# A change to a kernel

A Trainium2 kernel in Tile for eight cores. Each change is traced through the code before it is run; then its result is given, and at the end why.

## The inputs

From the reference program:

~~~python
D_MODEL = 1024
BATCH = 1
SEQ = 1024
DEPTH = 1
D_MIX = D_MODEL
M_HEADS = 4
M_DH = 96
M_W = M_HEADS * M_DH
M_CHUNK = 64
M_CONV = 4
A_HEADS = 6
A_KV = 2
A_DH = 64
A_W = A_HEADS * A_DH
A_KVW = A_KV * A_DH
WINDOW = 128
S_HEADS = 4
S_DH = 64
S_W = S_HEADS * S_DH
S_BLOCK = 128
EPS = 1e-6
SPLITS = (M_W, M_W, M_HEADS, M_HEADS, M_W,
          A_W, A_KVW, A_KVW, A_W,
          S_W, S_W, S_W, S_W)
N_IN = int(sum(SPLITS))
OFFSETS = tuple(int(o) for o in np.cumsum(SPLITS)[:-1])
kernel_name = "hymba_style_mlstm_swa_stickbreak"
_drawn_inputs = setup_float32
def setup_float32(seed: int = 0) -> dict:
    key = jax.random.key(0)
    ks = jax.random.split(key, 20)
    nrm = jax.random.normal
    f32 = jnp.float32
    d = D_MODEL
    return {
        "x": nrm(ks[0], (BATCH, SEQ, d), f32),
        "c": nrm(ks[1], (BATCH, d), f32),
        "w_mod": nrm(ks[2], (DEPTH, d, 3 * d), f32) * (0.5 * d ** -0.5),
        "b_mod": nrm(ks[3], (DEPTH, 3 * d), f32) * 0.02,
        "g_pre": 1.0 + 0.05 * nrm(ks[4], (DEPTH, d), f32),
        "g_post": 1.0 + 0.05 * nrm(ks[5], (DEPTH, d), f32),
        "w_in": nrm(ks[6], (DEPTH, d, N_IN), f32) * d ** -0.5,
        "m_conv_w": nrm(ks[7], (DEPTH, M_CONV, M_W), f32) * M_CONV ** -0.5,
        "m_conv_b": nrm(ks[8], (DEPTH, M_W), f32) * 0.02,
        "m_wq": nrm(ks[9], (DEPTH, M_HEADS, M_DH, M_DH), f32) * M_DH ** -0.5,
        "m_wk": nrm(ks[10], (DEPTH, M_HEADS, M_DH, M_DH), f32) * M_DH ** -0.5,
        "m_b_i": nrm(ks[11], (DEPTH, M_HEADS), f32) * 0.1,
        "m_b_f": 3.0 + 0.5 * nrm(ks[12], (DEPTH, M_HEADS), f32),
        "m_norm_g": 1.0 + 0.05 * nrm(ks[13], (DEPTH, M_W), f32),
        "m_skip": 1.0 + 0.05 * nrm(ks[14], (DEPTH, M_W), f32),
        "a_sinks": nrm(ks[15], (DEPTH, A_HEADS), f32) * 0.5,
        "w_out": nrm(ks[16], (DEPTH, D_MIX, d), f32) * D_MIX ** -0.5,
    }
def setup_float32(seed=0):
    import zlib
    import numpy as np
    out = dict(_drawn_inputs(seed))
    spreads = {}
    factors = {'g_post': 3.543,
     'm_conv_b': 7.75,
     'm_b_i': 200.0,
     'm_norm_g': 5.603,
     'm_skip': 8.0,
     'a_sinks': 140.601}
    for name, (base, spread) in spreads.items():
        noise = np.random.default_rng([zlib.crc32(name.encode()), seed]).standard_normal(out[name].shape)
        drawn = base * np.exp(spread * noise) if base else spread * noise
        out[name] = __import__('jax').numpy.asarray(drawn.astype(out[name].dtype))
    for name, factor in factors.items():
        out[name] = (out[name] * factor).astype(out[name].dtype)
    return out
def setup_inputs():
    return {k: jnp.asarray(v).astype(jnp.bfloat16) for k, v in setup_float32(0).items()}
~~~

## The kernel

This version passes the check below.

~~~python
import numpy as np
import ml_dtypes
import concourse.bass as bass
from concourse import mybir
from concourse.libnrt import PhysicalAddress, logical_to_physical_core_id
from concourse.kernels.custom_comms.operand import get_peer_info
BF = mybir.dt.bfloat16
F32 = mybir.dt.float32
ALU = mybir.AluOpType
ACTF = mybir.ActivationFunctionType
AX = mybir.AxisListType
CORES = ("core_a", "core_b", "hbm")
GROUPS = [list(range(8))]
EPS = 1e-6
SLOPES = [2.0 ** (-8.0 * (n + 1) / 6.0) for n in range(6)]
O_MU, O_MV, O_MI, O_MZ = 0, 384, 768, 776
O_AQ, O_AK, O_AV, O_AZ = 1160, 1544, 1672, 1800
O_SQ, O_SK, O_SV, O_SZ = 2184, 2440, 2696, 2952
def input_shard_spec():
    return {
        "w_mod": (None, None, CORES),
        "b_mod": (None, CORES),
    }
def _peer(arm, r):
    logical = arm.logical - arm.logical % 8 + r
    d = PhysicalAddress.from_phys(logical_to_physical_core_id(logical, arm.node_id_4), node_id=arm.node_id_4)
    mask = get_peer_info(arm.pa, d).peer_dma_mask
    return d, mask, bin(mask).count("1")
def _tables():
    p = np.arange(128)
    tok = 2 * (p % 64) + p // 64
    ident = np.eye(128, dtype=np.float32)
    perm = np.zeros((128, 128), np.float32)
    perm[p, tok] = 1.0
    trin = -(tok[:, None] >= tok[None, :]).astype(np.float32)
    negones = -np.ones((128, 128), np.float32)
    bfc = np.concatenate([ident, trin, negones], axis=1).astype(ml_dtypes.bfloat16)
    smask = np.zeros((2, 128, 4, 128), np.float32)
    mmask = np.zeros((2, 128, 2, 128), np.float32)
    for h in range(2):
        t = 2 * p + h
        for b in range(2):
            s = 128 * b + tok
            smask[h, :, 1 - b] = np.where(s[:, None] < t[None, :], 0.0, -30000.0)
            mmask[h, :, b] = np.where(s[:, None] <= t[None, :], 0.0, -1e30)
        smask[h, :, 2] = smask[h, :, 0]
    f8 = np.ones((8, 144), np.float32)
    f8[:, 0:8] = np.eye(8)
    f8[:, 8:16] = np.triu(np.ones((8, 8)), 1)
    s2 = np.concatenate([tok, tok + 128])
    rel = (128 + tok[:, None] - s2[None, :]).astype(np.float32)
    ok = (rel >= 0) & (rel < 128)
    relt = np.zeros((2, 128, 256), np.float32)
    relt[0] = np.where(ok & (s2[None, :] >= 128), rel, 1e30)
    relt[1] = np.where(ok, rel, 1e30)
    flg = np.zeros((2, 128, 1), np.float32)
    flg[1] = 1.0
    return dict(
        bfc=bfc, perm=perm, f8=f8,
        smask=smask.reshape(2, 128, 512).astype(ml_dtypes.bfloat16),
        mmask=mmask.reshape(2, 128, 256).astype(ml_dtypes.bfloat16),
        relt=relt.astype(ml_dtypes.bfloat16), flg=flg,
    )
def kernel(tc, ins, outs):
    nc = tc.nc
    V, A, P, T, SP = nc.vector, nc.scalar, nc.gpsimd, nc.tensor, nc.sync
    out = outs[0]
    tabs = {k: nc.inline_tensor(v, name="tab_" + k) for k, v in _tables().items()}
    pid = nc.partition_id()
    h = nc.snap(pid % 2, min_val=0, max_val=1)
    prv = nc.snap((pid + 7) % 8, min_val=0, max_val=7)
    nz = nc.snap((pid + 7) // 8, min_val=0, max_val=1)
    with tc.sbuf_pool(name="sb", bufs=1) as sb, tc.psum_pool(name="ps", bufs=1) as pp:
        def tile(shape, dt, name, bufs=1, tag=None):
            return sb.tile(shape, dt, name=name, tag=tag or name, bufs=bufs)
        cnt = [0]
        def pst(shape, dt=F32, tag="mm", bufs=None):
            cnt[0] += 1
            return pp.tile(shape, dt, name=f"{tag}{cnt[0]}", tag=tag, bufs=bufs or {"mm": 3, "x": 2, "acc": 1}[tag])
        def after(b, a):
            b, a = getattr(b, "ins", b), getattr(a, "ins", a)
            tc.add_manual_dep(b, a.name, mybir.DependencyInfo(mybir.DependencyClass.NoSync, mybir.DependencyReason.DATA), reason="order")
            return b
        ms = tc.manual_schedule()
        ms.__enter__()
        zer = tile([128, 128], BF, "zer")
        zer5 = tile([128, 512], BF, "zer5")
        V.memset(zer5[:], 0.0)
        V.memset(zer[:], 0.0)
        xb2 = tile([128, 2, 1024], BF, "xb2")
        rowsA = tile([11, 128], BF, "rowsA")
        rowsG = tile([8, 128], BF, "rowsG")
        r8 = lambda ap: ap.rearrange("o (j p) -> (o j) p", p=128)
        ccol = tile([128, 8], BF, "ccol")
        wm = tile([128, 8, 384], BF, "wm")
        wmv = ins["w_mod"][0].rearrange("(p k) c -> p k c", k=8)
        bfc = tile([128, 384], BF, "bfc")
        ident, trin, negones = bfc[:, 0:128], bfc[:, 128:256], bfc[:, 256:384]
        A.dma_start(out=ccol[:], in_=ins["c"].rearrange("o (p k) -> (o p) k", k=8))
        A.dma_start(out=wm[:, 0:4], in_=wmv[:, 0:4])
        A.dma_start(out=wm[:, 4:8], in_=wmv[:, 4:8])
        A.preload_act_table_set("silu_and_others")
        P.dma_start(out=rowsA[8:11], in_=r8(ins["b_mod"]))
        P.dma_start(out=rowsA[0:8], in_=r8(ins["g_pre"]))
        rowsB = tile([28, 96], BF, "rowsB")
        P.dma_start(out=rowsB[0:16], in_=ins["m_conv_w"][0].rearrange("k (g c) -> (k g) c", c=96))
        P.dma_start(out=rowsB[16:20], in_=ins["m_conv_b"].rearrange("o (g c) -> (o g) c", c=96))
        P.dma_start(out=rowsB[20:24], in_=ins["m_norm_g"].rearrange("o (g c) -> (o g) c", c=96))
        P.dma_start(out=rowsB[24:28], in_=ins["m_skip"].rearrange("o (g c) -> (o g) c", c=96))
        P.dma_start(out=rowsG[:], in_=r8(ins["g_post"]))
        wi = ins["w_in"][0].rearrange("(k p) c -> p k c", p=128)
        bulk = []
        def bulk_dma(o, i):
            size = 2 if o.dtype == BF else 4
            for n_ in o.shape:
                size *= n_
            d = SP.dma_start(out=o, in_=i)
            ahead = 0
            for d0, s0 in reversed(bulk):
                if ahead >= 680000:
                    tc.add_manual_dep(d.ins, d0.ins.name, mybir.DependencyInfo(mybir.DependencyClass.Sync, mybir.DependencyReason.DATA), reason="bulk depth")
                    break
                ahead += s0
            bulk.append((d, size))
        def xload(b, who):
            xv = ins["x"][0, bass.ds(who * 128, 128)].rearrange("(t h) d -> h t d", h=2)
            for hh in range(2):
                bulk_dma(xb2[64 * hh:64 * hh + 64, b], xv[hh])
        xload(1, pid)
        bulk_dma(bfc[:], tabs["bfc"][:, :])
        xload(0, prv)
        def wload(name, c0, n, parts=2, tag=None):
            w = tile([128, 8, n], BF, name, tag=tag)
            st = 8 // parts
            for a in range(parts):
                bulk_dma(w[:, st * a:st * a + st], wi[:, st * a:st * a + st, c0:c0 + n])
            return w
        bif = tile([128, 2, 4], BF, "bif")
        P.dma_start(out=bif[:, 0], in_=ins["m_b_i"][0:1, :].partition_broadcast(128).rearrange("p o f -> p (o f)"))
        P.dma_start(out=bif[:, 1], in_=ins["m_b_f"][0:1, :].partition_broadcast(128).rearrange("p o f -> p (o f)"))
        wG = wload("wG", O_MI, 8, 1)
        wS = wload("wS", O_SQ, 512, 8)
        flg = tile([128, 1], F32, "flg")
        bulk_dma(flg[:], tabs["flg"][bass.ds(nz, 1)].rearrange("o p c -> (o p) c"))
        f8 = tile([8, 144], F32, "f8")
        bulk_dma(f8[:], tabs["f8"][:, :])
        ident8, stril8, ones8 = f8[:, 0:8], f8[:, 8:16], f8[:, 16:144]
        erow = f8[:, 16:144]
        perm = tile([128, 128], F32, "perm")
        bulk_dma(perm[:], tabs["perm"][:, :])
        wMu = wload("wMu", O_MU, 384, 4)
        smask = tile([128, 4, 128], BF, "smask")
        bulk_dma(smask[:], tabs["smask"][bass.ds(h, 1)].rearrange("o p (b t) -> (o p) b t", b=4))
        wSv = wload("wSv", O_SV, 256, 2)
        wqk = tile([96, 2, 4, 96], BF, "wqk")
        bulk_dma(wqk[:, 0], ins["m_wq"][0].rearrange("g d e -> d g e"))
        bulk_dma(wqk[:, 1], ins["m_wk"][0].rearrange("g d e -> d g e"))
        wMv = wload("wMn", O_MV, 384, 4)
        mmask = tile([128, 2, 128], BF, "mmask")
        bulk_dma(mmask[:], tabs["mmask"][bass.ds(h, 1)].rearrange("o p (b t) -> (o p) b t", b=2))
        wA = wload("wA", O_AQ, 640, 4)
        relt = tile([128, 256], BF, "relt")
        bulk_dma(relt[:], tabs["relt"][bass.ds(nz, 1)].rearrange("o p c -> (o p) c"))
        snk = tile([128, 6], BF, "snk")
        bulk_dma(snk[:], ins["a_sinks"][0:1, :].partition_broadcast(128).rearrange("p o f -> p (o f)"))
        wZm = wload("wZm", O_MZ, 384, 4)
        wZs = wload("wZs", O_SZ, 256, 2)
        wZa = wload("wZa", O_AZ, 384, 4, "wMn")
        wo = ins["w_out"][0]
        wo_as = tile([128, 5, 1024], BF, "wo_as")
        wo_m = tile([96, 4, 1024], BF, "wo_m")
        wov = wo[384:1024].rearrange("(b p) d -> p b d", p=128)
        wov2 = wo[0:384].rearrange("(g p) d -> p g d", p=96)
        for gg in range(0, 4, 2):
            bulk_dma(wo_m[:, gg:gg + 2], wov2[:, gg:gg + 2])
        for b in range(0, 5, 2):
            bulk_dma(wo_as[:, b:min(b + 2, 5)], wov[:, b:min(b + 2, 5)])
        epsc = tile([128, 1], F32, "epsc")
        V.memset(epsc[:], EPS)
        onesr = tile([128, 128], F32, "onesr")
        V.memset(onesr[:], 1.0)
        onesb = tile([128, 128], BF, "onesb")
        V.memset(onesb[:], 1.0)
        vMs = tile([128, 8, 97], BF, "vMs")
        V.memset(vMs[:, :, 96:97], 1.0)
        moda = tile([128, 8, 3], F32, "moda")
        gMs, gMr = [tile([128, 8, 2], F32, n) for n in ("gMs", "gMr")]
        qkMs, qkMr = [tile([96, 8, 192], BF, n) for n in ("qkMs", "qkMr")]
        vMr = tile([128, 8, 97], BF, "vMr")
        qkSs, qkSr = [tile([64, 8, 192], BF, n) for n in ("qkSs", "qkSr")]
        vSs, vSr = [tile([128, 8, 64], BF, n) for n in ("vSs", "vSr")]
        ymS, ymr = [tile([96, 8, 64], BF, n) for n in ("ymS", "ymr")]
        ysS, ysr = [tile([128, 8, 64], BF, n) for n in ("ysS", "ysr")]
        shared = [moda, gMr, qkMr, vMr, qkSr, vSr, ymr, ysr]
        cc_ctx = tc.collective(replica_groups=GROUPS, shared_outs=[s_[:] for s_ in shared], sems=8)
        cc = cc_ctx.__enter__()
        def coll(k, out_ap, in_ap, **pat):
            inc = cc.remote_dma_broadcast_einops(out_ap, in_ap, remote_sem=cc.sems[k], **pat)
            trig = cc.last_trigger
            cc.wait_inc(cc.sems[k], inc, acquire=[out_ap])
            return trig
        A2A = dict(rearrange="R p S f -> S p R f")
        def keep_warm(n):
            warm = pst([128, 512], tag="acc")
            for _ in range(n):
                T.matmul(warm[:], zer[:], zer5[:], start=True, stop=True, skip_group_check=True)
        keep_warm(8)
        A.activation(ccol[:], ccol[:], ACTF.Silu)
        A.preload_act_table_set("natural_log_exp_and_others")
        mps = pst([128, 3])
        for i in range(3):
            for k in range(8):
                T.matmul(mps[:, i:i + 1], wm[:, k, 128 * i:128 * (i + 1)], ccol[:, k:k + 1], start=(k == 0), stop=(k == 7))
        tps = pst([128, 11], BF)
        T.transpose(tps[:], rowsA[:], ident[0:11, 0:11])
        colA = tile([128, 11], BF, "colA")
        V.tensor_copy(colA[:], tps[:])
        junk = tile([128, 1024], BF, "junk")
        ssx = tile([128, 2], F32, "ssx")
        rx = tile([128, 2], F32, "rx")
        xn = tile([128, 2, 1024], BF, "xn")
        xps = [pst([128, 2, 8, 128], BF, tag="x") for _ in range(2)]
        KD = 5
        modm = tile([128, 3], F32, "modm")
        hT = tile([128, 8, 2, 128], BF, "hT")
        gs = tile([128, 8], F32, "gs")
        modf = moda[:].rearrange("p r f -> p (r f)")
        def norm1(b):
            A.activation(junk[:], xb2[:, b], ACTF.Square, accum_out=ssx[:, b:b + 1])
            A.activation(rx[:, b:b + 1], ssx[:, b:b + 1], ACTF.Ln, bias=epsc[:], scale=1.0 / 1024)
            A.activation(rx[:, b:b + 1], rx[:, b:b + 1], ACTF.Exp, scale=-0.5)
        def norm2(b):
            V.tensor_scalar(xn[:, b], xb2[:, b], rx[:, b:b + 1], None, ALU.mult)
        def norm3(b, tiles):
            for k in range(8):
                T.transpose(tiles[k], xn[:, b, 128 * k:128 * (k + 1)], ident)
        def modulate(b, tiles, ks, act):
            for k in ks:
                if act:
                    A.activation(hT[:, k, b], tiles[k], ACTF.Identity, bias=modf[:, k:k + 1], scale=gs[:, k:k + 1])
                else:
                    V.tensor_scalar(hT[:, k, b], tiles[k], gs[:, k:k + 1], modf[:, k:k + 1], ALU.mult, ALU.add)
        V.tensor_tensor(modm[:], mps[:], colA[:, 8:11], ALU.add)
        norm1(1)
        tpb = pst([96, 28], BF)
        T.transpose(tpb[:], rowsB[:], ident[0:28, 0:28])
        colB = tile([96, 28], F32, "colB")
        V.tensor_copy(colB[:], tpb[:])
        tpg = pst([128, 8], BF)
        T.transpose(tpg[:], rowsG[:], ident[0:8, 0:8])
        colG = tile([128, 8], BF, "colG")
        V.tensor_copy(colG[:], tpg[:])
        keep_warm(5)
        cdiag = tile([96, 4, 4, 96], BF, "cdiag")
        cw = colB[:, 0:16].rearrange("p (k g) -> p g k", k=4)
        def cdiags(gg):
            P.tensor_tensor(cdiag[:, gg], ident[0:96, 0:96].unsqueeze(1).to_broadcast([96, 4, 96]), cw[:, gg].unsqueeze(2).to_broadcast([96, 4, 96]), ALU.mult)
        tl = [[xps[k // KD][:, 1 - b, k % KD] for k in range(8)] for b in range(2)]
        coll(0, moda[:], modm[:], repeat="R p f -> S p R f")
        V.tensor_scalar(xn[:, 1], xb2[:, 1], rx[:, 1:2], None, ALU.mult)
        norm3(1, tl[1])
        norm1(0)
        cdiags(0)
        keep_warm(5)
        V.scalar_tensor_tensor(gs[:], modf[:, 8:16], 1.0, colA[:, 0:8], ALU.add, ALU.mult)
        modulate(1, tl[1], range(0, KD), False)
        modulate(1, tl[1], range(KD, 8), True)
        def proj(ps, lhs, rhs):
            for k in range(8):
                T.matmul(ps, lhs(k), rhs(k), start=(k == 0), stop=(k == 7))
        own = lambda k: hT[:, k, 1]
        both = lambda k: hT[:, k].rearrange("p b t -> p (b t)")
        gh = lambda ap: ap.rearrange("p (g h) f -> p g h f", h=2)
        S = {}
        hU = tile([128, 8, 2, 66], BF, "hU")
        def prev_t():
            norm3(0, tl[0])
        def g_proj():
            psg = pst([128, 8])
            proj(psg[:], own, lambda k: wG[:, k])
            gsrc = psg[:].rearrange("p (q g) -> p g q", q=2).unsqueeze(2).to_broadcast([128, 4, 2, 2])
            bsrc = bif[:].rearrange("p q g -> p g q").unsqueeze(2).to_broadcast([128, 4, 2, 2])
            V.tensor_tensor(gh(gMs[:]), gsrc, bsrc, ALU.add)
            coll(1, gMr[:], gMs[:], **A2A)
        def mv_proj():
            S["n"] = psn = pst([128, 384])
            proj(psn[:], own, lambda k: wMv[:, k])
        def mv_evict():
            A.copy(gh(vMs[:])[:, :, 0, 0:96], S["n"][:].rearrange("p (g w) -> p g w", g=4))
        def hu_own():
            V.tensor_copy(hU[:, :, :, 2:66], hT[:, :, 1].rearrange("p k (q t) -> p k q t", q=2))
        def prev_d():
            modulate(0, tl[0], range(0, KD), False)
        def prev_a():
            modulate(0, tl[0], range(KD, 8), True)
        def hu_halo():
            V.tensor_scalar(hU[:, :, :, 0:2], hT[:, :, 0].rearrange("p k (q t) -> p k q t", q=2)[:, :, :, 62:64], flg[:], None, ALU.mult)
        qkv = qkSs[:].rearrange("p (b e h) f -> p b e h f", e=2, h=2)
        def sq_proj():
            S["sq"] = psq_ = pst([128, 2, 128])
            for b in range(2):
                proj(psq_[:, b], lambda k: wS[:, k, 128 * b:128 * b + 128], own)
        def sk_proj():
            S["sk"] = psk_ = pst([128, 2, 128])
            for b in range(2):
                proj(psk_[:, b], lambda k: wS[:, k, 256 + 128 * b:256 + 128 * b + 128], own)
        def sq_evict():
            for e in range(2):
                rows = slice(64 * e, 64 * e + 64)
                A.copy(qkv[:, :, e, :, 128:192], S["sq"][rows].rearrange("p b (h t) -> p b h t", h=2))
        def sk_evict():
            for e in range(2):
                rows = slice(64 * e, 64 * e + 64)
                V.tensor_scalar(qkv[:, :, e, 0, 0:128], S["sk"][rows], 0.125, None, ALU.mult)
            V.tensor_copy(gh(qkSs[:])[:, :, 1, 0:128], gh(qkSs[:])[:, :, 0, 0:128])
            coll(4, qkSr[:], qkSs[:], **A2A)
        def sv_proj():
            S["sv"] = psv = pst([128, 256])
            proj(psv[:], own, lambda k: wSv[:, k])
        def sv_evict():
            A.copy(gh(vSs[:]), S["sv"][:].rearrange("p (g w) -> p g w", g=4).unsqueeze(2).to_broadcast([128, 4, 2, 64]))
            coll(5, vSr[:], vSs[:], **A2A)
        NP = 4
        PW = 1024 // NP
        zts = [tile([128, 7, PW], BF, f"zt{q}", tag=("wS", "zt1", "zt2", "zt3")[q]) for q in range(NP)]
        yf = tile([8, 128], F32, "yf")
        yc = tile([8, 128], F32, "yc")
        li = tile([8, 128], F32, "li")
        nlf = tile([8, 128], F32, "nlf")
        nB = tile([8, 128], F32, "nB")
        av_ = tile([8, 128], F32, "av_")
        Mg = tile([8, 128], F32, "Mg")
        nBh = tile([8, 64], F32, "nBh")
        Mh = tile([8, 64], F32, "Mh")
        blk = tile([8, 8, 64], F32, "blk")
        msc = tile([1, 9], F32, "msc")
        mm_ = tile([8, 64], F32, "mm_")
        Mrow = tile([128, 4, 128], F32, "Mrow")
        acol = tile([128, 12], F32, "acol")
        emn = tile([128, 4], F32, "emn")
        argd = tile([128, 2, 4, 128], F32, "argd", tag="xn")
        half_t = lambda ap: ap.rearrange("r (t q) -> r q t", q=2)[:, bass.ds(h, 1), :].rearrange("r o t -> r (o t)")
        def gate0():
            S["g"] = gps = pst([8, 2, 128])
            for q in range(2):
                T.matmul(gps[:, q], gMr[:, :, q], perm[:], start=True, stop=True)
        def gate1():
            gps = S["g"]
            A.activation(yc[:], gps[:, 1], ACTF.Exp, scale=-1.0)
            A.activation(yc[:], yc[:], ACTF.Ln, bias=1.0)
            V.tensor_scalar(yf[:], gps[:, 1], -1.0, None, ALU.mult)
            V.tensor_copy(li[:], gps[:, 0])
            V.memset(msc[:, 0:1], 0.0)
        def gate2():
            V.scalar_tensor_tensor(nlf[:], yf[:], 40.0, yc[:], ALU.max, ALU.min)
            V.tensor_tensor_scan(nB[:], ones8, nlf[:], 0.0, ALU.mult, ALU.add)
            ops_ = pst([8, 1])
            T.matmul(ops_[:], stril8, nB[:, 127:128], start=True, stop=True)
            V.scalar_tensor_tensor(av_[:], nB[:], ops_[:], li[:], ALU.add, ALU.add)
            V.tensor_tensor_scan(Mg[:], ones8, av_[:], -1e30, ALU.mult, ALU.max)
            V.tensor_scalar(nBh[:], half_t(nB[:]), ops_[:], None, ALU.add)
        def gate3():
            mps1 = pst([1, 8])
            T.matmul(mps1[:], Mg[:, 127:128], ident8, start=True, stop=True)
            V.tensor_tensor_scan(msc[:, 1:9], ones8[0:1, 0:8], mps1[:], 0.0, ALU.mult, ALU.max)
        def gate4():
            mps2 = pst([8, 1])
            T.matmul(mps2[:], msc[:, 0:8], onesr[0:1, 0:1], start=True, stop=True)
            V.tensor_scalar(Mh[:], half_t(Mg[:]), mps2[:], None, ALU.max)
            V.tensor_tensor(mm_[:], Mh[:], nBh[:], ALU.subtract)
        def gate5():
            V.tensor_tensor(blk[:], Mh[:].unsqueeze(1).to_broadcast([8, 8, 64]), ident8.unsqueeze(2).to_broadcast([8, 8, 64]), ALU.mult)
            mrp = pst([128, 8, 64])
            T.matmul(mrp[:].rearrange("p r t -> p (r t)"), erow[:, 0:128], blk[:].rearrange("p r t -> p (r t)"), start=True, stop=True)
            aps = pst([128, 16])
            for q in range(2):
                T.matmul(aps[64 * q:64 * q + 64, 0:8], av_[:].rearrange("r (t q) -> r q t", q=2)[:, q], ident8, start=True, stop=True)
                T.matmul(aps[64 * q:64 * q + 64, 8:12], mm_[:], ident8.rearrange("k (i q) -> k q i", q=2)[:, q], start=True, stop=True)
            A.copy(Mrow[:].rearrange("p i t -> p (i t)"), mrp[:].rearrange("p r t -> p (r t)"))
            V.tensor_copy(acol[:], aps[:, 0:12])
            V.tensor_scalar(emn[:], acol[:, 8:12], -1.0, 40.0, ALU.mult, ALU.min)
        def gate6():
            for b in range(2):
                V.scalar_tensor_tensor(argd[:, b], Mrow[:], -1.0, mmask[:, b].unsqueeze(1).to_broadcast([128, 4, 128]), ALU.mult, ALU.add)
        uT = tile([96, 4, 3, 66], BF, "uT")
        cu = tile([96, 4, 128], BF, "cu")
        cue = tile([96, 4, 128], F32, "cue")
        U = {}
        def u_head(gg):
            if gg % 2 == 0:
                U[gg // 2] = pst([96, 2, 2, 66])
            proj(U[gg // 2][:, gg % 2], lambda k: wMu[:, k, 96 * gg:96 * gg + 96], lambda k: hU[:, k])
        def u_evict(b):
            A.copy(uT[:, 2 * b:2 * b + 2, 0:2], U[b][:])
        def u_shift():
            V.tensor_copy(uT[:, :, 2, 0:65], uT[:, :, 0, 1:66])
        def conv(b):
            if b == 0:
                U["c"] = psc = pst([96, 4, 128])
                T.matmul(psc[:], rowsB[:], ident[0:28, 16:20].unsqueeze(2).to_broadcast([28, 4, 128]), start=True, stop=False, skip_group_check=True)
            psc = U["c"]
            for gg in (2 * b, 2 * b + 1):
                for kk in range(4):
                    o = 2 + (kk - 3) // 2
                    c = (kk + 1) % 2
                    T.matmul(psc[:, gg], cdiag[:, gg, kk], uT[:, gg, c:c + 2, o:o + 64], start=False, stop=(kk == 3), skip_group_check=True)
        def conv_act():
            A.activation(cue[:], U["c"][:], ACTF.Exp, scale=-1.0)
            A.activation(cue[:], cue[:], ACTF.Ln, bias=1.0)
            A.activation(cue[:], cue[:], ACTF.Exp, scale=-1.0)
        def conv_fin():
            V.tensor_tensor(cu[:], U["c"][:], cue[:], ALU.mult)
        def qk_mm():
            U["q"] = pst([96, 4, 128])
            U["k"] = pst([96, 4, 128])
            for gg in range(4):
                T.matmul(U["q"][:, gg], wqk[:, 0, gg], cu[:, gg], start=True, stop=True)
            for gg in range(4):
                T.matmul(U["k"][:, gg], wqk[:, 1, gg], cu[:, gg], start=True, stop=True)
        def qk_evict():
            A.activation(gh(qkMs[:])[:, :, :, 128:192], U["q"][:].rearrange("p g (h t) -> p g h t", h=2), ACTF.Identity, scale=float(96 ** -0.5))
        def qk_evict2():
            V.tensor_copy(gh(qkMs[:])[:, :, 0, 0:128], U["k"][:])
            V.tensor_copy(gh(qkMs[:])[:, :, 1, 0:128], gh(qkMs[:])[:, :, 0, 0:128])
            coll(3, qkMr[:], qkMs[:], **A2A)
        JC = {}
        GRP = {}
        LAYOUT = (((7, 6, 5, 4), (0, 128, 256, 512), None), ((3, 2), (0, 512), 384), ((1, 0), (0, 512), 512))
        spt = {}
        accs = tile([128, 2, 512], BF, "accs")
        p76 = tile([128, 128], BF, "p76")
        vS2 = tile([128, 8, 2, 64], BF, "vS2")
        Ats = {}
        def st_z(gi):
            js, offs, w = LAYOUT[gi]
            X = pst([128, 1024], tag="x")
            for j, o in zip(js, offs):
                c0 = 128 * (j // 2)
                JC[j] = (X, o, c0, 512 - c0)
            view = lambda ap: ap[:, 0:768] if w is None else ap.rearrange("p (b c) -> p b c", b=2)[:, :, 0:w]
            GRP[gi] = (js, X, view)
            if gi == 0:
                T.matmul(X[:, 0:512], ident, smask[:].rearrange("p b t -> p (b t)"), start=True, stop=False, skip_group_check=True)
            for j in js:
                _, o, c0, n = JC[j]
                T.matmul(X[:, o:o + n], qkSr[:, j, 0:128], qkSr[:, c0 // 64:8, 128:192], start=(j <= 4), stop=False, skip_group_check=True)
                if j <= 4:
                    T.matmul(X[:, o:o + 128], ident, smask[:, 1 - j % 2], start=False, stop=False, skip_group_check=True)
        def st_e(gi):
            js, X, view = GRP[gi]
            S["e", gi] = e1 = tile([128, 1024], F32, "e1", bufs=2)
            A.activation(view(e1[:]), view(X[:]), ACTF.Exp)
            A.activation(view(e1[:]), view(e1[:]), ACTF.Ln, bias=1.0)
        def st_sp(gi):
            js, X, view = GRP[gi]
            sp = tile([128, 1024], BF, f"sp{gi}")
            V.scalar_tensor_tensor(view(sp[:]), view(X[:]), 40.0, view(S["e", gi][:]), ALU.max, ALU.min)
            for j in js:
                spt[j] = sp[:, JC[j][1]:JC[j][1] + JC[j][3]]
        def ones_mm(j, rhs, c0):
            X, o, jc0, n = JC[j]
            d = c0 - jc0
            T.matmul(X[:, o + d:o + n], negones, rhs, start=False, stop=False, skip_group_check=True)
        def st_t(gi):
            js, X, view = GRP[gi]
            for j in js:
                _, o, c0, n = JC[j]
                T.matmul(X[:, o:o + n], trin, spt[j], start=False, stop=False, skip_group_check=True)
            if gi == 0:
                V.tensor_tensor(p76[:], spt[7], spt[6], ALU.add)
                ones_mm(6, spt[7], 384)
                ones_mm(4, spt[5], 256)
                ones_mm(5, p76[:], 384)
                ones_mm(4, p76[:], 384)
            elif gi == 1:
                ones_mm(2, spt[3], 128)
                ones_mm(3, accs[:, 0, 256:512], 256)
                ones_mm(2, accs[:, 0, 256:512], 256)
            else:
                ones_mm(0, spt[1], 0)
                ones_mm(1, accs[:, 1, 128:512], 128)
                ones_mm(0, accs[:, 1, 128:512], 128)
        def st_acc(gi):
            if gi == 0:
                V.tensor_tensor(accs[:, 0, 256:512], spt[5], spt[4], ALU.add)
                V.tensor_tensor(accs[:, 0, 384:512], accs[:, 0, 384:512], p76[:], ALU.add)
            else:
                V.tensor_tensor(accs[:, 1, 128:512], spt[3], spt[2], ALU.add)
                V.tensor_tensor(accs[:, 1, 256:512], accs[:, 1, 256:512], accs[:, 0, 256:512], ALU.add)
        def st_a(gi):
            js, X, view = GRP[gi]
            Ats[gi] = tile([128, 1024], BF, "At", bufs=2)
            A.activation(view(Ats[gi][:]), view(X[:]), ACTF.Exp)
        def st_v(gi):
            js, X, view = GRP[gi]
            if gi == 0:
                S["av"] = pst([128, 512], tag="acc")
                T.matmul(S["av"][:], zer[:], zer5[:], start=True, stop=False, skip_group_check=True)
            for j in js:
                _, o, c0, n = JC[j]
                T.matmul(S["av"][:, c0:512], vS2[:, j].rearrange("p d c -> p (d c)"), Ats[gi][:, o:o + n], start=False, stop=(j == 0), skip_group_check=True)
        def vm_send():
            P.tensor_copy(gh(vMs[:])[:, :, 1, 0:96], gh(vMs[:])[:, :, 0, 0:96])
            coll(2, vMr[:], vMs[:], **A2A)
        def zt_clear(q):
            P.memset(zts[q][:], 0.0)
        def st_vdup():
            P.tensor_copy(vS2[:], vSr[:].unsqueeze(2).to_broadcast([128, 8, 2, 64]))
        def st_out():
            A.copy(ysS[:].rearrange("p r t -> p (r t)"), S["av"][:])
            coll(7, ysr[:], ysS[:], **A2A)
        Pm = {}
        ssm = tile([128, 4], F32, "ssm")
        dab = tile([128, 4], F32, "dab")
        jk2 = tile([128, 96], F32, "jk2")
        hn = tile([128, 4, 96], BF, "hn")
        def ml_d(j):
            c0 = 128 * (j // 2)
            n = 512 - c0
            S["D", j] = D = tile([128, 512], F32, "D", bufs=3)
            A.activation(D[:, 0:128], argd[:, j % 2, j // 2], ACTF.Exp, bias=acol[:, j:j + 1])
            if n > 128:
                A.activation(D[:, 128:n], Mrow[:].rearrange("p i t -> p (i t)")[:, c0 + 128:512], ACTF.Exp, bias=acol[:, j:j + 1], scale=-1.0)
        def ml_p(j):
            c0 = 128 * (j // 2)
            n = 512 - c0
            ps = pst([128, 512])
            T.matmul(ps[:, 0:n], qkMr[:, j, 0:128], qkMr[:, c0 // 64:8, 128:192], start=True, stop=True)
            Pm[j] = tile([128, 512], BF, f"Pm{j}")
            V.tensor_tensor(Pm[j][:, c0:512], ps[:, 0:n], S["D", j][:, 0:n], ALU.mult)
        def ml_num(i):
            if i == 0:
                S["num"] = pst([128, 4, 97])
            num = S["num"]
            for j in range(2 * i + 2):
                T.matmul(num[:, i], Pm[j][:, 128 * i:128 * i + 128], vMr[:, j], start=(j == 0), stop=(j == 2 * i + 1))
        def ml_norm():
            num = S["num"]
            for i in range(4):
                A.activation(jk2[:], num[:, i, 0:96], ACTF.Square, accum_out=ssm[:, i:i + 1])
        def ml_norm2():
            num = S["num"]
            V.tensor_copy(dab[:], num[:, :, 96])
            V.scalar_tensor_tensor(dab[:], dab[:], -1.0, dab[:], ALU.mult, ALU.max)
            V.tensor_tensor(dab[:], dab[:], emn[:], ALU.max)
            V.tensor_tensor(dab[:], dab[:], dab[:], ALU.mult)
            V.tensor_scalar(dab[:], dab[:], EPS, None, ALU.mult)
        def ml_norm3():
            V.scalar_tensor_tensor(ssm[:], ssm[:], 1.0 / 96, dab[:], ALU.mult, ALU.add)
            A.activation(ssm[:], ssm[:], ACTF.Ln)
            A.activation(ssm[:], ssm[:], ACTF.Exp, scale=-0.5)
        def ml_out():
            V.tensor_tensor(hn[:], S["num"][:, :, 0:96], ssm[:].unsqueeze(2).to_broadcast([128, 4, 96]), ALU.mult)
        def ml_out2():
            hps = pst([96, 4, 128], BF)
            for i in range(4):
                T.transpose(hps[:, i], hn[:, i], ident)
            V.tensor_copy(ymS[:].rearrange("p r t -> p (r t)"), hps[:].rearrange("p i t -> p (i t)"))
            coll(6, ymr[:], ymS[:], **A2A)
        qA = tile([128, 3, 128], BF, "qA")
        kA = tile([128, 2, 256], BF, "kA")
        avN = tile([128, 2, 128], BF, "avN")
        snf = tile([128, 6], F32, "snf")
        Sf = tile([128, 6, 256], F32, "Sf", tag="wMu")
        mx = tile([128, 6], F32, "mx")
        sbias = tile([128, 6, 256], F32, "sbias", tag="wm")
        ngm = tile([128, 6], F32, "ngm")
        es = tile([128, 6], F32, "es")
        Pa = tile([128, 6, 256], BF, "Pa")
        sums = tile([128, 6], F32, "sums")
        PT = tile([128, 6, 2, 128], BF, "PT")
        ya = tile([128, 3, 128], BF, "ya")
        def sw_q():
            S["swq"] = psq = pst([128, 3, 128])
            for b in range(3):
                proj(psq[:, b], lambda k: wA[:, k, 128 * b:128 * b + 128], own)
        def sw_qe():
            A.activation(qA[:], S["swq"][:], ACTF.Identity, scale=0.125)
        def sw_k():
            S["swk"] = psk = pst([128, 256])
            proj(psk[:], lambda k: wA[:, k, 384:512], both)
        def sw_ke():
            for kv in range(2):
                V.tensor_copy(kA[64 * kv:64 * kv + 64, kv], S["swk"][64 * kv:64 * kv + 64])
            for kv in range(2):
                V.tensor_copy(kA[64 - 64 * kv:128 - 64 * kv, kv], kA[64 * kv:64 * kv + 64, kv])
        def sw_v():
            S["swv"] = psav = pst([128, 2, 128])
            for b in range(2):
                proj(psav[:, b], lambda k: hT[:, k, b], lambda k: wA[:, k, 512:640])
        def sw_ve():
            A.copy(avN[:], S["swv"][:])
        def sw_s(n):
            b, e = n // 2, n % 2
            ps = pst([128, 256])
            rows = slice(64 * e, 64 * e + 64)
            T.matmul(ps[:], qA[rows, b], kA[rows, n // 3], start=True, stop=True)
            V.tensor_tensor_reduce(Sf[:, n], ps[:], sbias[:, n], 1.0, snf[:, n:n + 1], ALU.add, ALU.max, mx[:, n:n + 1])
        def sw_b(n):
            P.tensor_scalar(sbias[:, n], relt[:], float(-SLOPES[n]), None, ALU.mult)
        def sw_max0():
            V.tensor_copy(snf[:], snk[:])
        def sw_max2():
            V.tensor_scalar(ngm[:], mx[:], -1.0, None, ALU.mult)
            V.tensor_tensor(es[:], snf[:], mx[:], ALU.subtract)
        def sw_e(a):
            for n in range(3 * a, 3 * a + 3):
                A.activation(Pa[:, n], Sf[:, n], ACTF.Exp, bias=ngm[:, n:n + 1], accum_out=sums[:, n:n + 1])
            if a:
                A.activation(es[:], es[:], ACTF.Exp)
        def sw_n():
            V.tensor_tensor(sums[:], sums[:], es[:], ALU.add)
            V.reciprocal(sums[:], sums[:])
        def sw_t(b):
            S["tp", b] = tp = pst([128, 2, 2, 128], BF)
            for e in range(2):
                for kb in range(2):
                    T.transpose(tp[:, e, kb], Pa[:, 2 * b + e, 128 * kb:128 * kb + 128], ident)
        def sw_te(b):
            (A.copy if b == 0 else V.tensor_copy)(PT[:, 2 * b:2 * b + 2], S["tp", b][:])
        yan = tile([128, 6, 64], BF, "yan")
        def sw_v2():
            psa = pst([128, 6, 64])
            for n in range(6):
                kv = n // 3
                for kb in range(2):
                    T.matmul(psa[:, n], PT[:, n, kb], avN[:, kb, 64 * kv:64 * kv + 64], start=(kb == 0), stop=(kb == 1))
            S["psa"] = psa
        def sw_y():
            V.tensor_tensor(yan[:], S["psa"][:], sums[:].unsqueeze(2).to_broadcast([128, 6, 64]), ALU.mult)
        def sw_o():
            S["ya"] = psb = pst([128, 3, 128], BF, tag="acc")
            for b in range(3):
                T.transpose(psb[:, b], yan[:, 2 * b:2 * b + 2].rearrange("p n d -> p (n d)"), ident)
        zM = tile([96, 4, 128], BF, "zM")
        zA = tile([128, 3, 128], BF, "zA")
        zS = tile([128, 2, 128], BF, "zS")
        skc = tile([96, 4, 128], BF, "skc")
        ngz = tile([96, 4, 128], BF, "ngz")
        skz = tile([96, 4, 128], BF, "skz")
        ym = tile([96, 4, 128], BF, "ym")
        ys = tile([128, 2, 128], BF, "ys")
        def z_proj(name, shape, w, n, m):
            S[name] = ps = pst(shape)
            for b in range(n):
                proj(ps[:, b], lambda k: w[:, k, m * b:m * b + m], own)
        def z_act(name, shape):
            S[name, "e"] = e = tile(shape, F32, name + "e")
            A.activation(e[:], S[name][:], ACTF.Exp, scale=-1.0)
            A.activation(e[:], e[:], ACTF.Ln, bias=1.0)
            A.activation(e[:], e[:], ACTF.Exp, scale=-1.0)
        def z_fin(name, z):
            V.tensor_tensor(z[:], S[name][:], S[name, "e"][:], ALU.mult)
        def sk_pre():
            P.tensor_tensor(skc[:], cu[:], colB[:, 24:28].unsqueeze(2).to_broadcast([96, 4, 128]), ALU.mult)
        def ya_fin():
            V.tensor_tensor(ya[:], S["ya"][:], zA[:], ALU.mult)
        def emn_exp():
            A.activation(emn[:], emn[:], ACTF.Exp)
        def ym_pre():
            V.tensor_tensor(skz[:], skc[:], zM[:], ALU.mult)
            V.tensor_tensor(ngz[:], zM[:], colB[:, 20:24].unsqueeze(2).to_broadcast([96, 4, 128]), ALU.mult)
        def ym_fin():
            V.tensor_tensor(ym[:], ymr[:].rearrange("p (g h) t -> p g (h t)", h=2), ngz[:], ALU.mult)
            V.tensor_tensor(ym[:], ym[:], skz[:], ALU.add)
        def ys_fin():
            for e in range(2):
                rows = slice(64 * e, 64 * e + 64)
                yv = ysr[rows].rearrange("p (b e h) t -> p b e h t", e=2, h=2)[:, :, e]
                V.tensor_tensor(ys[rows].rearrange("p b (h t) -> p b h t", h=2), yv, zS[rows].rearrange("p b (h t) -> p b h t", h=2), ALU.mult)
        ggc = tile([128, 8], F32, "ggc")
        ggr = tile([128, 1024], F32, "ggr")
        dg = tile([128, 8, 128], BF, "dg")
        def gg_pre():
            P.tensor_tensor(ggc[:], modf[:, 16:24], colG[:], ALU.mult)
            for j in range(8):
                P.tensor_scalar(dg[:, j], ident, ggc[:, j:j + 1], None, ALU.mult)
        def gg_row(half):
            S["gg", half] = ps = pst([128, 512])
            T.matmul(ps[:], onesb[:], dg[:, 4 * half:4 * half + 4].rearrange("p j c -> p (j c)"), start=True, stop=True)
        def gg_evict(half):
            A.copy(ggr[:, 512 * half:512 * half + 512], S["gg", half][:])
        fin = tile([128, 1024], BF, "fin")
        so = tile([128, 2], F32, "so")
        ro = tile([128, 1], F32, "ro")
        yg = tile([128, 1024], F32, "yg", tag="wm")
        first = [True, True]
        def o_alloc():
            S["po"] = [pst([128, 512], tag="x") for _ in range(2)]
        def out_mm(items, halves, last):
            po = S["po"]
            for half in halves:
                for n_, (l, r) in enumerate(items):
                    T.matmul(po[half][:], l, r[:, 512 * half:512 * half + 512], start=first[half], stop=(last and n_ == len(items) - 1), skip_group_check=True)
                    first[half] = False
        def o_m(halves=(0, 1), last=False):
            out_mm([(ym[:, gg], wo_m[:, gg]) for gg in range(4)], halves, last)
        def o_s(halves=(0, 1), last=False):
            out_mm([(ys[:, b], wo_as[:, 3 + b]) for b in range(2)], halves, last)
        def o_a(halves=(0, 1), last=False):
            out_mm([(ya[:, b], wo_as[:, b]) for b in range(3)], halves, last)
        def zM_proj():
            z_proj("zM", [96, 4, 128], wZm, 4, 96)
        def zS_proj():
            z_proj("zS", [128, 2, 128], wZs, 2, 128)
        def zA_proj():
            z_proj("zA", [128, 3, 128], wZa, 3, 128)
        def zM_act():
            z_act("zM", [96, 4, 128])
        def zS_act():
            z_act("zS", [128, 2, 128])
        def zA_act():
            z_act("zA", [128, 3, 128])
        def zM_fin():
            z_fin("zM", zM)
        def zS_fin():
            z_fin("zS", zS)
        def zA_fin():
            z_fin("zA", zA)
        norm2(0)
        g_proj()
        hu_own()
        cdiags(1)
        sq_proj()
        prev_t()
        prev_d()
        prev_a()
        hu_halo()
        sk_proj()
        sq_evict()
        sk_evict()
        cdiags(2)
        gate0()
        gate1()
        u_head(0)
        u_head(1)
        cdiags(3)
        u_evict(0)
        gate2()
        u_head(2)
        gate3()
        u_head(3)
        u_evict(1)
        gate4()
        st_z(0)
        st_e(0)
        u_shift()
        sv_proj()
        sv_evict()
        gate5()
        conv(0)
        conv(1)
        conv_act()
        keep_warm(1)
        st_z(1)
        gg_pre()
        mv_proj()
        mv_evict()
        vm_send()
        conv_fin()
        st_e(1)
        sk_pre()
        st_vdup()
        qk_mm()
        st_sp(0)
        qk_evict()
        qk_evict2()
        sw_b(0)
        sw_b(1)
        sw_b(2)
        sw_b(3)
        sw_b(4)
        sw_b(5)
        zt_clear(0)
        st_t(0)
        gate6()
        st_acc(0)
        st_a(0)
        ml_d(0)
        st_sp(1)
        keep_warm(2)
        sw_k()
        sw_ke()
        st_t(1)
        st_acc(1)
        st_z(2)
        ml_d(1)
        st_v(0)
        sw_q()
        st_e(2)
        sw_qe()
        st_a(1)
        sw_max0()
        sw_s(0)
        sw_s(1)
        st_sp(2)
        ml_p(0)
        st_v(1)
        ml_d(2)
        ml_d(3)
        ml_p(1)
        ml_p(2)
        st_t(2)
        sw_v()
        sw_ve()
        st_a(2)
        ml_p(3)
        gg_row(0)
        gg_evict(0)
        sw_s(2)
        ml_d(4)
        ml_p(4)
        ml_d(5)
        sw_s(3)
        ml_p(5)
        st_v(2)
        ml_d(7)
        st_out()
        zt_clear(1)
        ml_d(6)
        sw_s(4)
        ml_p(6)
        ml_p(7)
        emn_exp()
        ml_num(0)
        ml_num(1)
        ml_num(2)
        ml_num(3)
        sw_s(5)
        ml_norm2()
        ml_norm()
        ml_norm3()
        sw_max2()
        ml_out()
        sw_e(0)
        zt_clear(2)
        zt_clear(3)
        zM_proj()
        sw_e(1)
        zM_act()
        zS_proj()
        sw_n()
        ml_out2()
        zS_act()
        sw_t(0)
        keep_warm(2)
        sw_te(0)
        keep_warm(3)
        zM_fin()
        ym_pre()
        sw_t(1)
        sw_te(1)
        sw_t(2)
        sw_te(2)
        zS_fin()
        zA_proj()
        zA_act()
        sw_v2()
        sw_y()
        gg_row(1)
        gg_evict(1)
        sw_o()
        ys_fin()
        o_alloc()
        o_s()
        ym_fin()
        zA_fin()
        o_m()
        ya_fin()
        o_a((0,), True)
        po = S["po"]
        o_a((1,), True)
        A.activation(junk[:, 0:512], po[0][:], ACTF.Square, accum_out=so[:, 0:1])
        A.activation(junk[:, 512:1024], po[1][:], ACTF.Square, accum_out=so[:, 1:2])
        V.tensor_tensor(yg[:, 0:512], po[0][:], ggr[:, 0:512], ALU.mult)
        V.tensor_tensor(ro[:], so[:, 0:1], so[:, 1:2], ALU.add)
        A.activation(ro[:], ro[:], ACTF.Ln, bias=epsc[:], scale=1.0 / 1024)
        A.activation(ro[:], ro[:], ACTF.Exp, scale=-0.5)
        V.tensor_tensor(yg[:, 512:1024], po[1][:], ggr[:, 512:1024], ALU.mult)
        for q in range(NP):
            cs = slice(PW * q, PW * q + PW)
            V.scalar_tensor_tensor(fin[:, cs], yg[:, cs], ro[:], xb2[:, 1, cs], ALU.mult, ALU.add)
        cc_ctx.__exit__(None, None, None)
        ms.__exit__(None, None, None)
        with tc.collective(replica_groups=GROUPS, shared_outs=[z_[:] for z_ in zts], sems=NP) as cf:
            for arm in tc.SwitchCoreId([mybir.EngineType.Pool], n=128):
                r = arm.logical % 8
                if r != 0:
                    d, mask, _ = _peer(arm, 0)
                    for q in range(NP):
                        cf.remote_dma(zts[q][:, r - 1], fin[:, PW * q:PW * q + PW], remote_sem=cf.sems[q], pid=d.pnc, routing_id=d.rid, dma_engine_mask=mask)
                else:
                    cf.wait_entry_barrier(synchronizes=[])
                    total = sum(_peer(arm, q)[2] for q in range(1, 8))
                    for q in range(NP):
                        cf.wait_inc(cf.sems[q], total, acquire=[zts[q][:]])
        ov = out[0].rearrange("(r t h) d -> h t r d", r=8, h=2)
        for q in range(NP):
            cs = slice(PW * q, PW * q + PW)
            if q % 2 == 0:
                cs2 = slice(PW * q, PW * q + 2 * PW)
                SP.dma_start(out=ov[0][:, 0, cs2], in_=fin[0:64, cs2])
                A.dma_start(out=ov[1][:, 0, cs2], in_=fin[64:128, cs2])
            SP.dma_start(out=ov[0][:, 1:8, cs], in_=zts[q][0:64])
            A.dma_start(out=ov[1][:, 1:8, cs], in_=zts[q][64:128])
~~~

## The check

Each version is built for the chip and then run in the instruction-level simulator with its race detector on. The run must end, and the outputs must be finite and agree with the reference within bounds. A version can fail by a data race, a semaphore race, a deadlock, NaN or inf, wrong values, a read of memory that it has not written, or a refusal by the build. The simulator fills memory that was never written with NaN and refuses most reads of bytes that still belong to an earlier tile. Tile gives a tile its slot at its first write; tiles of one tag take their slots in the order in which the code first writes them, while other ready work may be reordered; a deadlock over slots is found when the kernel is built. The race detector takes semaphore waits and drains, with what follows from them, as order. Queue order serves between TensorE's matmuls and transposes, except in the row-tile case below; on another engine it does not order a compute instruction's write after an earlier compute instruction's read, whatever the distance. It also counts as data races, when nothing orders them, two engines on one PSUM bank and 32-partition quadrant, reads included; two matmuls from different row tiles of one tiling mode into one bank and quadrant; and two Pool instructions in which different Q7 cores both read or both write the same 16 partitions, the cores being counted from each operand's start partition. A wait on an engine's compute instruction covers its earlier compute instructions. Most reads of SBUF or PSUM bytes last written under another tensor's name are refused, padding included.

## Change 1, to the kernel above

~~~diff
--- before.py
+++ after.py
@@ -744,129 +744,124 @@
         gate4()
         st_z(0)
         st_e(0)
-        u_shift()
+        conv(0)
+        gate5()
+        conv(1)
+        conv_act()
         sv_proj()
         sv_evict()
-        gate5()
-        conv(0)
-        conv(1)
-        conv_act()
-        keep_warm(1)
         st_z(1)
-        gg_pre()
+        st_sp(0)
+        st_t(0)
+        st_acc(0)
+        st_e(1)
+        conv_fin()
+        sw_max0()
+        qk_mm()
+        st_a(0)
         mv_proj()
         mv_evict()
         vm_send()
-        conv_fin()
-        st_e(1)
-        sk_pre()
         st_vdup()
-        qk_mm()
-        st_sp(0)
-        qk_evict()
-        qk_evict2()
         sw_b(0)
         sw_b(1)
         sw_b(2)
+        qk_evict()
+        st_sp(1)
+        qk_evict2()
         sw_b(3)
         sw_b(4)
         sw_b(5)
-        zt_clear(0)
-        st_t(0)
-        gate6()
-        st_acc(0)
-        st_a(0)
-        ml_d(0)
-        st_sp(1)
-        keep_warm(2)
-        sw_k()
-        sw_ke()
         st_t(1)
         st_acc(1)
         st_z(2)
+        st_a(1)
+        gate6()
+        st_e(2)
+        sw_k()
+        st_v(0)
+        sw_ke()
+        sw_q()
+        ml_d(0)
+        st_sp(2)
+        sw_qe()
+        st_v(1)
+        st_t(2)
         ml_d(1)
-        st_v(0)
-        sw_q()
-        st_e(2)
-        sw_qe()
-        st_a(1)
-        sw_max0()
+        ml_p(0)
         sw_s(0)
+        st_a(2)
+        ml_p(1)
         sw_s(1)
-        st_sp(2)
-        ml_p(0)
-        st_v(1)
+        zt_clear(0)
+        gg_pre()
+        sk_pre()
+        zM_proj()
         ml_d(2)
+        sw_v()
+        st_v(2)
+        zM_act()
+        st_out()
+        sw_s(2)
         ml_d(3)
-        ml_p(1)
+        sw_s(3)
         ml_p(2)
-        st_t(2)
-        sw_v()
+        ml_num(0)
         sw_ve()
-        st_a(2)
         ml_p(3)
-        gg_row(0)
-        gg_evict(0)
-        sw_s(2)
+        ml_num(1)
         ml_d(4)
+        sw_s(4)
+        ml_d(5)
+        sw_s(5)
         ml_p(4)
-        ml_d(5)
-        sw_s(3)
         ml_p(5)
-        st_v(2)
+        sw_max2()
+        ml_num(2)
+        ml_d(6)
         ml_d(7)
-        st_out()
-        zt_clear(1)
-        ml_d(6)
-        sw_s(4)
+        emn_exp()
         ml_p(6)
         ml_p(7)
-        emn_exp()
-        ml_num(0)
-        ml_num(1)
-        ml_num(2)
         ml_num(3)
-        sw_s(5)
+        zM_fin()
         ml_norm2()
         ml_norm()
+        sw_e(0)
         ml_norm3()
-        sw_max2()
         ml_out()
-        sw_e(0)
-        zt_clear(2)
-        zt_clear(3)
-        zM_proj()
         sw_e(1)
-        zM_act()
+        ml_out2()
         zS_proj()
+        ym_pre()
         sw_n()
-        ml_out2()
+        zA_proj()
         zS_act()
         sw_t(0)
-        keep_warm(2)
         sw_te(0)
-        keep_warm(3)
-        zM_fin()
-        ym_pre()
         sw_t(1)
         sw_te(1)
         sw_t(2)
         sw_te(2)
+        zA_act()
         zS_fin()
-        zA_proj()
-        zA_act()
         sw_v2()
         sw_y()
+        gg_row(0)
+        gg_evict(0)
         gg_row(1)
         gg_evict(1)
+        zA_fin()
         sw_o()
+        zt_clear(1)
+        zt_clear(2)
+        zt_clear(3)
         ys_fin()
         o_alloc()
         o_s()
         ym_fin()
-        zA_fin()
+        ya_fin()
         o_m()
-        ya_fin()
         o_a((0,), True)
         po = S["po"]
         o_a((1,), True)
~~~

### Trace

1. Hunks, in the diff's order.
- After `st_e(0)`: `u_shift()` goes; `conv(0)`, `gate5()`, `conv(1)`, `conv_act()` come at once. Touches uT, cu's PSUM tile and the gate tiles (tag mm).
- `keep_warm(1)` goes (tag acc); `sv_proj`/`sv_evict` move after the conv; `gg_pre`, `sk_pre`, `zt_clear(0)` move later.
- `st_sp(0)`, `st_t(0)`, `st_acc(0)`, `st_a(0)` move earlier, around `conv_fin` and `qk_mm` (tags x, e1, At).
- `gate6`, `sw_k`, `sw_q`, `ml_d`, `ml_p`, `sw_s` are re-interleaved (tags mm, D).
- `zM_proj`/`zM_act` move up; `ml_num(i)` is spread between the `ml_p` calls.
- Tail: all remaining keep_warm calls of the hunk go; `zA_proj`, `gg_row`, `zt_clear(1..3)`, `ya_fin` move.

2. Does any added line restore `u_shift()`? The function is `V.tensor_copy(uT[:, :, 2, 0:65], uT[:, :, 0, 1:66])`. The kernel called it once, between `st_e(0)` and `sv_proj()`. Among the plus lines, `conv(0)` takes that place and no later plus line names `u_shift`. The lines before the hunk contain only its definition. The call is therefore dropped, not moved.

3. Who else writes plane 2 of uT? uT is `[96, 4, 3, 66]`. `u_evict(b)` writes `uT[:, 2 * b:2 * b + 2, 0:2]`, which is heads 0-1 then 2-3, planes 0 and 1, all 66 columns. No other line writes uT. Its tag is its own name, so no earlier tile held the slot through that tag.

4. Does conv read plane 2? With `o = 2 + (kk - 3) // 2` and `c = (kk + 1) % 2`:
- kk=0: o = 2 + (-2) = 0, c = 1, so planes 1:3, columns 0:64.
- kk=1: o = 1, c = 0, planes 0:2, columns 1:65.
- kk=2: o = 2 + (-1) = 1, c = 1, planes 1:3, columns 1:65.
- kk=3: o = 2, c = 0, planes 0:2, columns 2:66.

Taps 0 and 2 read plane 2, columns 0 to 64, exactly the 65 columns `u_shift` wrote. The first such read is `T.matmul(psc[:, gg], cdiag[:, gg, kk], uT[:, gg, c:c + 2, o:o + 64], ...)` at gg=0, kk=0. It happens on every core and every schedule, on bytes with no writer.

5. Could the build stop first on a slot cycle? Tag mm has 3 slots.
- `conv(0)` holds "c"; gate5 adds mrp and aps, making 3, both read inside gate5. `sv` comes and goes. "c" ends at `conv_fin`, ahead of `qk_mm`.
- q, k and "n" make 3; `mv_evict` frees n, and the two qk evictions free the rest before `sw_k`.
- zM, swv and one `sw_s`/`ml_p` tile make 3; `ml_num(0)` takes a slot after `ml_p(2)` is multiplied out, giving zM, swv, num. `sw_ve` then frees swv before `ml_p(3)`. `zM_fin` and `ml_out` free the others.
- zS and zA leave one slot, which the three `sw_t` tiles use in turn, each with its `sw_te` before the next.

No tile waits for a reader placed later in the code.

6. Other tags. x: X0 ends at `st_a(0)` before `st_z(2)`; X1 and X2 end before `o_alloc`. acc: av runs from `st_v(0)` to `st_out`, with no keep_warm between, and `sw_o` follows. D (3): d0 and d1 are read by `ml_p(0)`, `ml_p(1)`; d2 and d3 before d4; d6 and d7 after p4 and p5. At (2): `st_v(0)` precedes `st_a(2)`. e1 (2): `st_sp(0)` precedes `st_e(2)`. These are free of cycles.

7. Value order elsewhere: `gate6` before `ml_d(0)`, `sw_max0` before `sw_s(0)`, `st_acc(0)` before `st_t(1)`, Pm 0..2i+1 before each `ml_num(i)`, `emn_exp` before `ml_norm2`, `sk_pre` and `zM_fin` before `ym_pre`, `gg_pre` before `gg_row(0)`, `zA_fin` and `sw_o` before `ya_fin`. The collectives keep their order 4, 5, 2, 3, 7, 6. Nothing else breaks.

8. Weighing: the only fault found is the unwritten plane of uT, and it is certain on every schedule. The simulator's fill there is NaN, so if the read itself were let through, psc, cu and both q and k would turn NaN; E is the second choice. The read is met first, in the conv matmul, well before any output. The forecast is a failure by a read of memory that was never written.

Verdict before the run: it reads memory that it has not written, or goes out of bounds (chance of passing: 2 in 100).

### Result

The version read memory that it had not written, or went out of bounds.

~~~text
concourse.bass_interp.WorkerFailure: Worker process crashed during simulation: 1 (exit code 1), 2 (exit code 1), 4 (exit code 1), 5 (exit code 1), 6 (exit code 1), 7 (exit code 1), 8 (exit code 1)
Worker 1 raised RuntimeError: Attempt to read data for sbuf tensor uT_417 (id: 85) accessed memory that's partially uninitialized
(The other workers' errors are in this exception's `raised`, and on stderr.)
~~~

## Trying a fix

Steps 2 to 4 found it: `uT_417` in the message is `uT`, whose plane 2 lost its only writer when the change deleted `u_shift()`. The repair must write columns 0:65 after both `u_evict` calls and ahead of `conv(0)`.

~~~diff
--- before.py
+++ after.py
@@ -745,4 +745,5 @@
         st_z(0)
         st_e(0)
+        u_shift()
         conv(0)
         gate5()
~~~

With `u_shift()` back before `conv(0)`, taps 0 and 2 find all 65 columns of plane 2 written, and Tile makes the matmuls wait for the copy. It takes no PSUM slot, so the mm count stays at most 3. The remaining risk is a second fault in the re-interleaved calls that the early stop hid; a recount of the slots, the orders of values and the collectives shows none. Chance of passing: 90 in 100.

The patched version passed the check.

The pass confirms that the deleted call was the fault and that no second fault in the reordered calls stops the check. The patched version was not run on a chip. The patch cures the fault; it gives up only the deletion of `u_shift()`.

The try's "must write columns 0:65 after both `u_evict` calls and ahead of `conv(0)`" is too strong. `conv(0)` reads heads 0 and 1 only, so a copy of heads 2 and 3 could follow, before `conv(1)`.

## Why change 1 failed

The deciding rule, that bytes must be written before they are read, is the checker's, and the message applies it. Before the change, `u_shift()` stood after both evictions and before `conv(0)`, and that protected the taps. Column 65 of plane 2 stays unwritten and unread.

A chip would be harmed: by the code, two of the four convolution taps would multiply whatever SBUF held there, and cu, q and k depend on the sum. Not run.

The trace in hindsight. Steps 2 to 4 decided it, and they hold. Recounting o as 0, 1, 1, 2 and c as 1, 0, 1, 0 gives the trace's values. The orders in step 7, collectives 4, 5, 2, 3, 7, 6 included, also recount correctly, and the patched version's pass agrees with the finding of steps 5 to 7 that nothing else breaks.

The first result settles step 8's doubt: the read itself is refused before NaN can spread. No step rested on left-out lines.

To carry over. When a change reorders a long list of calls to helper functions, match every removed call to an added one; for any call left unmatched, list the bytes it wrote and check whether a later read, with its indices worked out, still covers bytes that no other line writes first.
